# Moving the sample-token state update of the RWKV layer from VectorE to GpSimd, with the two reductions left on VectorE

A Trainium2 kernel in raw Bass, reviewed for correctness before it was run.

## The reference

~~~python
import jax
import jax.numpy as jnp
from jax import lax
import numpy as np
D_MODEL = 1024
BATCH = 1
SEQ = 256
DEPTH = 2
DEC_BATCH = 8
DEC_SEQ = 1
PAST_LEN = 2048
PAGE_SIZE = 128
N_MIXERS = 2
N_RWKV = (DEPTH + 1) // 2
N_MLA = DEPTH // 2
RW_HEAD = 64
RW_HEADS = D_MODEL // RW_HEAD
RW_DECAY_LORA = 64
RW_AAA_LORA = 64
RW_MV_LORA = 32
RW_GATE_LORA = 128
RW_GN_EPS = 64e-5
MLA_HEADS = 16
MLA_Q_LORA = 384
MLA_KV_LORA = 256
MLA_NOPE = 64
MLA_ROPE = 32
MLA_V = 64
MLA_SCALE = (MLA_NOPE + MLA_ROPE) ** -0.5
ROPE_THETA = 10000.0
Q_BLOCK = 128
PEER_HEADS = 8
PEER_N_KEYS = 128
PEER_N_EXPERTS = PEER_N_KEYS * PEER_N_KEYS
PEER_TOPK = 16
PEER_D_KEY = 256
PEER_BLOCK = 128
NORM_EPS = 1e-6
kernel_name = 'rwkv7_mla_peer_hybrid_step'
F32 = jnp.float32
def rms_norm(x, g):
    xf = x.astype(F32)
    y = xf * lax.rsqrt(jnp.mean(xf * xf, axis=-1, keepdims=True) + NORM_EPS)
    return y.astype(x.dtype) * g
def head_group_norm(y, w, b):
    B, T = y.shape[:2]
    yf = y.astype(F32)
    yc = yf - jnp.mean(yf, axis=-1, keepdims=True)
    var = jnp.mean(yc * yc, axis=-1, keepdims=True)
    yn = (yc * lax.rsqrt(var + RW_GN_EPS)).astype(y.dtype).reshape(B, T, D_MODEL)
    return yn * w + b
def wkv7_scan(r, decay, k, v, kk, a, s0):
    xs = tuple(jnp.moveaxis(t.astype(F32), 1, 0) for t in (r, decay, k, v, kk, a))
    def step(s, inp):
        r_t, w_t, k_t, v_t, kk_t, a_t = inp
        s_kk = jnp.einsum('bhvk,bhk->bhv', s, kk_t)
        s = (s * w_t[:, :, None, :]
             - s_kk[..., None] * (kk_t * a_t)[:, :, None, :]
             + v_t[..., None] * k_t[:, :, None, :])
        return s, jnp.einsum('bhvk,bhk->bhv', s, r_t)
    s, ys = lax.scan(step, s0.astype(F32), xs)
    return jnp.moveaxis(ys, 0, 1).astype(r.dtype), s.astype(s0.dtype)
def rwkv7_mix(h, shift_prev, wkv0, v_first, vres, mu, w_in, w0, w1, w2, a0, a1, a2,
              g1, g2, k_k, k_a, r_k, ln_w, ln_b, w_out):
    B, T, _ = h.shape
    prev = jnp.concatenate([shift_prev[:, None, :].astype(h.dtype), h[:, :-1]], axis=1)
    xx = prev - h
    xr, xw, xk, xv, xa, xg = [h + xx * mu[m] for m in range(6)]
    r, k, v = jnp.einsum('gbtd,gde->gbte', jnp.stack([xr, xk, xv]), w_in)
    w_log = -jax.nn.softplus(-(w0 + jnp.tanh(xw @ w1) @ w2).astype(F32)) - 0.5
    decay = jnp.exp(-jnp.exp(w_log))
    a = jax.nn.sigmoid(a0 + (xa @ a1) @ a2)
    g = jax.nn.sigmoid(xg @ g1) @ g2
    if vres is not None:
        v0, v1, v2 = vres
        v = v + (v_first - v) * jax.nn.sigmoid(v0 + (xv @ v1) @ v2)
    def heads(t):
        return t.reshape(B, T, RW_HEADS, RW_HEAD)
    kk = heads(k * k_k).astype(F32)
    kk = kk * lax.rsqrt(jnp.maximum(jnp.sum(kk * kk, axis=-1, keepdims=True), 1e-24))
    k = k * (1.0 + (a - 1.0) * k_a)
    r_h, k_h, v_h = heads(r), heads(k), heads(v)
    y, wkv = wkv7_scan(r_h, heads(decay), k_h, v_h, kk, heads(a), wkv0)
    y = head_group_norm(y, ln_w, ln_b)
    bonus = jnp.sum(r_h * k_h * r_k, axis=-1, keepdims=True) * v_h
    y = y + bonus.reshape(B, T, D_MODEL)
    return (y * g) @ w_out, v, h[:, -1], wkv
def rope_tables(pos):
    inv = ROPE_THETA ** (-jnp.arange(0, MLA_ROPE, 2, dtype=F32) / MLA_ROPE)
    ang = pos.astype(F32)[:, None] * inv[None, :]
    return jnp.cos(ang), jnp.sin(ang)
def apply_rope(x, cos, sin):
    half = x.shape[-1] // 2
    x1 = x[..., :half].astype(F32)
    x2 = x[..., half:].astype(F32)
    return jnp.concatenate([x1 * cos - x2 * sin, x2 * cos + x1 * sin], axis=-1).astype(x.dtype)
def split_kvb(w_kvb):
    w = w_kvb.reshape(MLA_KV_LORA, MLA_HEADS, MLA_NOPE + MLA_V)
    return w[..., :MLA_NOPE], w[..., MLA_NOPE:]
def mla_keys(ckv, w_uk, kn_nope):
    return rms_norm(jnp.einsum('...c,chd->...hd', ckv, w_uk), kn_nope)
def mla_scores(q_nope, q_pe, k_nope, k_pe):
    s = (jnp.einsum('bqhd,bkhd->bhqk', q_nope, k_nope)
         + jnp.einsum('bqhr,bkr->bhqk', q_pe, k_pe))
    return s.astype(F32) * MLA_SCALE
def mla_prompt_attention(q_nope, q_pe, k_nope, k_pe, v):
    B, S = q_nope.shape[:2]
    k_pos = jnp.arange(S)
    def block(start):
        qn = lax.dynamic_slice_in_dim(q_nope, start, Q_BLOCK, axis=1)
        qp = lax.dynamic_slice_in_dim(q_pe, start, Q_BLOCK, axis=1)
        s = mla_scores(qn, qp, k_nope, k_pe)
        q_pos = start + jnp.arange(Q_BLOCK)
        s = jnp.where(k_pos[None, :] <= q_pos[:, None], s, -jnp.inf)
        p = jax.nn.softmax(s, axis=-1)
        return jnp.einsum('bhqk,bkhv->bqhv', p.astype(v.dtype), v)
    o = lax.map(block, jnp.arange(0, S, Q_BLOCK))
    return jnp.moveaxis(o, 0, 1).reshape(B, S, MLA_HEADS, MLA_V)
def mla_sample_attention(q_nope, q_pe, ckv_new, k_nope_new, k_pe_new, pool_ckv, pool_kpe,
                         page_table, w_uk, w_uv, kn_nope):
    B, T = q_nope.shape[:2]
    def merge(carry, s, ckv):
        m, l, acc = carry
        m_new = jnp.maximum(m, jnp.max(s, axis=-1))
        corr = jnp.exp(m - m_new)
        p = jnp.exp(s - m_new[..., None])
        l = l * corr + jnp.sum(p, axis=-1)
        acc = acc * corr[..., None] + jnp.einsum('bhqk,bkc->bhqc', p, ckv.astype(F32))
        return (m_new, l, acc)
    def page_step(carry, p_idx):
        phys = page_table[:, p_idx]
        ckv = pool_ckv[phys]
        s = mla_scores(q_nope, q_pe, mla_keys(ckv, w_uk, kn_nope), pool_kpe[phys])
        return merge(carry, s, ckv), None
    init = (jnp.full((B, MLA_HEADS, T), -jnp.inf, F32),
            jnp.zeros((B, MLA_HEADS, T), F32),
            jnp.zeros((B, MLA_HEADS, T, MLA_KV_LORA), F32))
    carry, _ = lax.scan(page_step, init, jnp.arange(page_table.shape[1]))
    s = mla_scores(q_nope, q_pe, k_nope_new, k_pe_new)
    s = jnp.where(jnp.tril(jnp.ones((T, T), dtype=bool)), s, -jnp.inf)
    _, l, acc = merge(carry, s, ckv_new)
    o = jnp.einsum('bhqc,chv->bqhv', acc / l[..., None], w_uv.astype(F32))
    return o.astype(q_nope.dtype)
def mla_mix(h, cos, sin, past, w_in, q_norm, kv_norm, w_qb, w_kvb, qn_nope, qn_rope,
            kn_nope, kn_rope, w_out):
    B, T, _ = h.shape
    proj = h @ w_in
    cq = rms_norm(proj[..., :MLA_Q_LORA], q_norm)
    ckv = rms_norm(proj[..., MLA_Q_LORA:MLA_Q_LORA + MLA_KV_LORA], kv_norm)
    k_pe = apply_rope(rms_norm(proj[..., MLA_Q_LORA + MLA_KV_LORA:], kn_rope), cos, sin)
    q = (cq @ w_qb).reshape(B, T, MLA_HEADS, MLA_NOPE + MLA_ROPE)
    q_nope = rms_norm(q[..., :MLA_NOPE], qn_nope)
    q_pe = apply_rope(rms_norm(q[..., MLA_NOPE:], qn_rope), cos[:, None], sin[:, None])
    w_uk, w_uv = split_kvb(w_kvb)
    k_nope = mla_keys(ckv, w_uk, kn_nope)
    if past is None:
        v = jnp.einsum('btc,chv->bthv', ckv, w_uv)
        o = mla_prompt_attention(q_nope, q_pe, k_nope, k_pe, v)
    else:
        pool_ckv, pool_kpe, page_table = past
        o = mla_sample_attention(q_nope, q_pe, ckv, k_nope, k_pe, pool_ckv, pool_kpe,
                                 page_table, w_uk, w_uv, kn_nope)
    return o.reshape(B, T, MLA_HEADS * MLA_V) @ w_out, ckv, k_pe
def peer_ffn(x, w_q, sub_keys, u_tab, v_tab):
    shape = x.shape
    xt = x.reshape(-1, D_MODEL)
    n = xt.shape[0]
    n_pad = (-n) % PEER_BLOCK
    blocks = jnp.pad(xt, ((0, n_pad), (0, 0))).reshape(-1, PEER_BLOCK, D_MODEL)
    n_cand = PEER_TOPK * PEER_TOPK
    def block(xb):
        q = (xb @ w_q).reshape(PEER_BLOCK, PEER_HEADS, 2, PEER_D_KEY // 2)
        s = jnp.einsum('thcd,cnd->thcn', q, sub_keys).astype(F32)
        s1, i1 = lax.top_k(s[:, :, 0], PEER_TOPK)
        s2, i2 = lax.top_k(s[:, :, 1], PEER_TOPK)
        cand_s = (s1[..., :, None] + s2[..., None, :]).reshape(PEER_BLOCK, PEER_HEADS, n_cand)
        cand_e = (i1[..., :, None] * PEER_N_KEYS + i2[..., None, :]).reshape(PEER_BLOCK, PEER_HEADS, n_cand)
        top_s, top_pos = lax.top_k(cand_s, PEER_TOPK)
        experts = jnp.take_along_axis(cand_e, top_pos, axis=-1)
        gate = jax.nn.softmax(top_s, axis=-1)
        act = jax.nn.gelu(jnp.einsum('thkd,td->thk', u_tab[experts], xb).astype(F32))
        return jnp.einsum('thk,thkd->td', (gate * act).astype(xb.dtype), v_tab[experts])
    y = lax.map(block, blocks).reshape(-1, D_MODEL)[:n]
    return y.reshape(shape)
def setup_inputs(seed: int = 0) -> dict:
    key = jax.random.key(seed)
    keys = iter(jax.random.split(key, 64))
    def nrm(shape, scale):
        return jax.random.normal(next(keys), shape, F32) * scale
    def gain(shape):
        return 1.0 + nrm(shape, 0.02)
    D = D_MODEL
    n_pages = PAST_LEN // PAGE_SIZE
    n_used = DEC_BATCH * n_pages
    n_pool = (5 * n_used + 3) // 4
    page_table = jax.random.permutation(next(keys), n_pool)[:n_used].reshape(DEC_BATCH, n_pages).astype(jnp.int32)
    nv = max(N_RWKV - 1, 0)
    return {
        'x_prompt': nrm((BATCH, SEQ, D), 1.0),
        'x_sample': nrm((DEC_BATCH, DEC_SEQ, D), 1.0),
        'cache_ckv': nrm((N_MLA, n_pool, PAGE_SIZE, MLA_KV_LORA), 1.0),
        'cache_kpe': nrm((N_MLA, n_pool, PAGE_SIZE, MLA_ROPE), 1.0),
        'page_table': page_table,
        'state_wkv': nrm((N_RWKV, DEC_BATCH, RW_HEADS, RW_HEAD, RW_HEAD), 0.3),
        'state_shift': nrm((N_RWKV, DEC_BATCH, D), 1.0),
        'norm_mix': gain((DEPTH, D)),
        'norm_ffn': gain((DEPTH, D)),
        'rw_mu': jax.random.uniform(next(keys), (N_RWKV, 6, D), F32),
        'rw_w_in': nrm((N_RWKV, 3, D, D), D ** -0.5),
        'rw_w0': nrm((N_RWKV, D), 0.5),
        'rw_w1': nrm((N_RWKV, D, RW_DECAY_LORA), D ** -0.5),
        'rw_w2': nrm((N_RWKV, RW_DECAY_LORA, D), 0.5 * RW_DECAY_LORA ** -0.5),
        'rw_a0': nrm((N_RWKV, D), 0.5),
        'rw_a1': nrm((N_RWKV, D, RW_AAA_LORA), D ** -0.5),
        'rw_a2': nrm((N_RWKV, RW_AAA_LORA, D), RW_AAA_LORA ** -0.5),
        'rw_v0': nrm((nv, D), 0.5),
        'rw_v1': nrm((nv, D, RW_MV_LORA), D ** -0.5),
        'rw_v2': nrm((nv, RW_MV_LORA, D), RW_MV_LORA ** -0.5),
        'rw_g1': nrm((N_RWKV, D, RW_GATE_LORA), D ** -0.5),
        'rw_g2': nrm((N_RWKV, RW_GATE_LORA, D), RW_GATE_LORA ** -0.5),
        'rw_k_k': 1.0 + nrm((N_RWKV, D), 0.1),
        'rw_k_a': 1.0 + nrm((N_RWKV, D), 0.1),
        'rw_r_k': nrm((N_RWKV, RW_HEADS, RW_HEAD), 0.1),
        'rw_ln_w': gain((N_RWKV, D)),
        'rw_ln_b': nrm((N_RWKV, D), 0.02),
        'rw_w_out': nrm((N_RWKV, D, D), D ** -0.5),
        'mla_w_in': nrm((N_MLA, D, MLA_Q_LORA + MLA_KV_LORA + MLA_ROPE), D ** -0.5),
        'mla_q_norm': gain((N_MLA, MLA_Q_LORA)),
        'mla_kv_norm': gain((N_MLA, MLA_KV_LORA)),
        'mla_w_qb': nrm((N_MLA, MLA_Q_LORA, MLA_HEADS * (MLA_NOPE + MLA_ROPE)), MLA_Q_LORA ** -0.5),
        'mla_w_kvb': nrm((N_MLA, MLA_KV_LORA, MLA_HEADS * (MLA_NOPE + MLA_V)), MLA_KV_LORA ** -0.5),
        'mla_qn_nope': gain((N_MLA, MLA_NOPE)),
        'mla_qn_rope': gain((N_MLA, MLA_ROPE)),
        'mla_kn_nope': gain((N_MLA, MLA_NOPE)),
        'mla_kn_rope': gain((N_MLA, MLA_ROPE)),
        'mla_w_out': nrm((N_MLA, MLA_HEADS * MLA_V, D), (MLA_HEADS * MLA_V) ** -0.5),
        'peer_w_q': nrm((DEPTH, D, PEER_HEADS * PEER_D_KEY), D ** -0.5),
        'peer_sub_keys': nrm((DEPTH, 2, PEER_N_KEYS, PEER_D_KEY // 2), (PEER_D_KEY // 2) ** -0.5),
        'peer_u': nrm((DEPTH, PEER_N_EXPERTS, D), D ** -0.5),
        'peer_v': nrm((DEPTH, PEER_N_EXPERTS, D), 0.2),
    }
def reference(x_prompt, x_sample, cache_ckv, cache_kpe, page_table, state_wkv, state_shift,
              norm_mix, norm_ffn,
              rw_mu, rw_w_in, rw_w0, rw_w1, rw_w2, rw_a0, rw_a1, rw_a2, rw_v0, rw_v1, rw_v2,
              rw_g1, rw_g2, rw_k_k, rw_k_a, rw_r_k, rw_ln_w, rw_ln_b, rw_w_out,
              mla_w_in, mla_q_norm, mla_kv_norm, mla_w_qb, mla_w_kvb, mla_qn_nope, mla_qn_rope,
              mla_kn_nope, mla_kn_rope, mla_w_out,
              peer_w_q, peer_sub_keys, peer_u, peer_v):
    def trunk(x, pos, shift_init, wkv_init, past):
        cos, sin = rope_tables(pos)
        v_first = None
        shifts, wkvs, ckvs, kpes = [], [], [], []
        for i in range(DEPTH):
            j = i // N_MIXERS
            h = rms_norm(x, norm_mix[i])
            if i % N_MIXERS == 0:
                vres = None if j == 0 else (rw_v0[j - 1], rw_v1[j - 1], rw_v2[j - 1])
                out, v, s_last, wkv_last = rwkv7_mix(
                    h, shift_init[j], wkv_init[j], v_first, vres, rw_mu[j], rw_w_in[j],
                    rw_w0[j], rw_w1[j], rw_w2[j], rw_a0[j], rw_a1[j], rw_a2[j],
                    rw_g1[j], rw_g2[j], rw_k_k[j], rw_k_a[j], rw_r_k[j],
                    rw_ln_w[j], rw_ln_b[j], rw_w_out[j])
                if j == 0:
                    v_first = v
                shifts.append(s_last)
                wkvs.append(wkv_last)
            else:
                layer_past = None if past is None else (past[0][j], past[1][j], past[2])
                out, ckv, kpe = mla_mix(
                    h, cos, sin, layer_past, mla_w_in[j], mla_q_norm[j], mla_kv_norm[j],
                    mla_w_qb[j], mla_w_kvb[j], mla_qn_nope[j], mla_qn_rope[j],
                    mla_kn_nope[j], mla_kn_rope[j], mla_w_out[j])
                ckvs.append(ckv)
                kpes.append(kpe)
            x = x + out
            x = x + peer_ffn(rms_norm(x, norm_ffn[i]), peer_w_q[i], peer_sub_keys[i],
                             peer_u[i], peer_v[i])
        return x, jnp.stack(ckvs), jnp.stack(kpes), jnp.stack(wkvs), jnp.stack(shifts)
    b_p, s_p = x_prompt.shape[:2]
    shift0 = jnp.zeros((N_RWKV, b_p, D_MODEL), x_prompt.dtype)
    wkv0 = jnp.zeros((N_RWKV, b_p, RW_HEADS, RW_HEAD, RW_HEAD), state_wkv.dtype)
    y_prompt, ckv_prompt, kpe_prompt, wkv_prompt, shift_prompt = trunk(
        x_prompt, jnp.arange(s_p), shift0, wkv0, None)
    past_len = page_table.shape[1] * cache_ckv.shape[2]
    pos_sample = past_len + jnp.arange(x_sample.shape[1])
    y_sample, ckv_sample, kpe_sample, wkv_sample, shift_sample = trunk(
        x_sample, pos_sample, state_shift, state_wkv, (cache_ckv, cache_kpe, page_table))
    return (y_prompt, y_sample, ckv_prompt, kpe_prompt, wkv_prompt, shift_prompt,
            ckv_sample, kpe_sample, wkv_sample, shift_sample)
_drawn_inputs = setup_inputs
def setup_inputs(seed=0):
    import zlib
    import numpy as np
    out = dict(_drawn_inputs(seed))
    spreads = {}
    factors = {'cache_kpe': 3.03,
     'norm_ffn': 2.852,
     'rw_k_k': 2.955,
     'rw_ln_w': 3.205,
     'rw_ln_b': 3.047,
     'mla_q_norm': 8.0,
     'mla_kv_norm': 2.756,
     'mla_qn_nope': 8.0,
     'mla_qn_rope': 30.09,
     'mla_kn_nope': 8.0}
    for name, (base, spread) in spreads.items():
        noise = np.random.default_rng([zlib.crc32(name.encode()), seed]).standard_normal(out[name].shape)
        drawn = base * np.exp(spread * noise) if base else spread * noise
        out[name] = jnp.asarray(drawn.astype(out[name].dtype))
    for name, factor in factors.items():
        out[name] = (out[name] * factor).astype(out[name].dtype)
    return out
~~~

## The kernel before

This version passed the check below.

Parts that the change does not touch are left out, as marked.

~~~python
from contextlib import ExitStack
import numpy as np
import concourse.bass as bass
from concourse import mybir
F32 = mybir.dt.float32
F32R = mybir.dt.float32r
BF16 = mybir.dt.bfloat16
I32 = mybir.dt.int32
U32 = mybir.dt.uint32
ALU = mybir.AluOpType
ACT = mybir.ActivationFunctionType
AX = mybir.AxisListType
P = 128
D = 1024
DC = D // P
NP_ = 256
NS = 8
T = NP_ + NS
HEADS = 16
CH = 64
NCH = NP_ // CH
QL, KVL, ROPE = 384, 256, 32
QC = QL // P
SCALE = (64 + 32) ** -0.5
EPS = 1e-6
GN_EPS = 64e-5
NPAGE = 16
PAGES = NS * NPAGE
POOL = (5 * PAGES + 3) // 4
NSLOT = 16
POOL_SLOTS = range(1, NSLOT - 1, 2)
PH = 8
TOPK = 16
TT = [(0, 128), (128, 128), (256, 8)]
NEG = -1e30
VERY_NEG = -3e38
RING = 8
TILES = {}
# ... lines 39 to 44 left out
NTILES = _n
assert NTILES % RING == 0
GR = 2
HALF = P // 2
NG = HALF // GR
OHT = 8
OHS = 3
VECS = ["norm_mix0", "norm_mix1", "norm_ffn0", "norm_ffn1", "mu0", "mu1", "mu2", "mu3", "mu4", "mu5",
        "w0", "a0", "k_k", "k_a", "r_k", "ln_w", "ln_b"]
VCOL = {n: i * DC for i, n in enumerate(VECS)}
# ... lines 55 to 57 left out
NV = VCOL["kn_rope"] + 1
CONSTS = ["ident", "ones", "bd64", "bd32", "rot", "iota", "stack", "half0", "half1", "quar0", "quar1", "quar2", "quar3"]
CCOL = {n: i * P for i, n in enumerate(CONSTS)}
CCOL["amask"] = len(CONSTS) * P
NCONST = (len(CONSTS) + 3) * P
WMASKS = ["strict", "incl"] + [f"level{i}" for i in range(6)]
# ... lines 64 to 103 left out
def build(nc, x_t, shift_t, vecs, consts, wmasks, rope, wstream, sub_keys, mla_w, page_table, cache_t, cache_n,
          state, y_out, ckv_out, kpe_out, wkv_p_out, shift_out, wkv_s_out):
    ctx = ExitStack()
    with ctx:
        def sb(name, cols, dt=F32):
            return ctx.enter_context(nc.sbuf_tensor(name, [P, cols], dt))
        def sem(name):
            return ctx.enter_context(nc.semaphore(name))
        ARENA = 35240
# ... lines 113 to 124 left out
        ps = ctx.enter_context(nc.psum_tensor("ps", [P, 8, 512], F32))
        scr_in = nc.dram_tensor("scr_in", [6, NS, D], F32).ap()
        scr_y = nc.dram_tensor("scr_y", [NS, D], F32).ap()
# ... lines 128 to 181 left out
        NTl = [NTl0, NTl1]
        q4 = lambda a: a.rearrange("p (q n) -> p q n", q=4)
        mis = mix[1].rearrange("p c t -> p (c t)")
        Vrow = mis[:, 0:256].rearrange("p (j h v) -> p j h v", j=2, h=2)
        Pst = mis[:, 256:256 + 512].rearrange("p (c v) -> p c v", c=DC)
        st_q = [k_t.rearrange("p c t -> p (c t)")[:, i * D:(i + 1) * D].rearrange("p (v k) -> p v k", v=16) for i in range(2)]
        vflat = hbuf
        st_tmp = vflat[:, 0:D].rearrange("p (v k) -> p v k", v=16)
        skk = rsb[:, 0:16]
        y_smp = rsb[:, 64:128]
        top[0] = rw_top
        rows_sb = [A(2 * D)[0:NS, :], A(2 * D)[0:NS, :], Rb.rearrange("p c t -> p (c t)")[0:NS, :]]
        top[0] = 0
        G = arena[:, 0:HALF * T].rearrange("p (n t) -> p n t", n=HALF)
# ... lines 196 to 208 left out
        PASSES = ((0, 0), (0, 1), (1, 0))
# ... lines 210 to 219 left out
        S = A(3 * 16 * P, 3, 16, P)
# ... lines 221 to 233 left out
        qb = [A(T), A(T)]
        key_of = lambda i, k, nt: i16f[0:nt, i].rearrange("p (h two) k -> p h two k", two=2)[:, :, k, :
                                                          ].unsqueeze(2).broadcast_to([nt, PH, TOPK, TOPK])
        eq_rows = lambda e, nt: e[0:nt].rearrange("p h (a b) -> p h a b", a=TOPK)
        EQ_JOBS = ((0, 0), (0, 1), (1, 0), (1, 1))
        idx = idxb[:, :].rearrange("p (k t) -> p k t", k=3)
# ... lines 240 to 268 left out
        NPG = PAGES * HEADS
        SN = A(2 * NPG, PAGES, 2 * HEADS)
        SS = A(NPG, PAGES, HEADS)
# ... lines 272 to 276 left out
        PR = rs8.rearrange("p c t -> p (c t)")[:, 0:NPG].rearrange("p (g h) -> p g h", h=HEADS)
# ... lines 278 to 286 left out
        pg_half = [a[:, :].rearrange("p (g c n) -> p g c n", g=4, c=2) for a in (pg_hi, pg_lo)]
        ptab = ctx.enter_context(nc.sbuf_tensor("ptab", [1, PAGES], I32))
        consts_in = sem("consts_in")
        slot_in = [sem(f"slot_in{i}") for i in range(RING)]
        tile_used = sem("tile_used")
        bank_free = [sem(f"bank_free{i}") for i in range(8)]
        for_act = sem("for_act")
        for_dve = sem("for_dve")
        dve_step = sem("dve_step")
        act_step = sem("act_step")
        sq_ready = sem("sq_ready")
        rsq_in = sem("rsq_in")
        rsq_out = sem("rsq_out")
        xn_ready = sem("xn_ready")
        mix_ready = sem("mix_ready")
        lora_ready = sem("lora_ready")
        stat_ready = sem("stat_ready")
        proj_copied = sem("proj_copied")
        smp_ready = sem("smp_ready")
        smp_rows = sem("smp_rows")
        smp_out = sem("smp_out")
        smp_back = sem("smp_back")
        st_in = [sem(f"st_in{i}") for i in range(2)]
        st_done = sem("st_done")
        st_out = sem("st_out")
        ysm_out = sem("ysm_out")
        ysm_back = sem("ysm_back")
        ysm_T = sem("ysm_T")
        ld_scaled = sem("ld_scaled")
        cum_ready = sem("cum_ready")
        e_ready = sem("e_ready")
        ops_ready = sem("ops_ready")
        rows_act = sem("rows_act")
        rows_dve = sem("rows_dve")
        nt_ready = sem("nt_ready")
        lt_ready = sem("lt_ready")
        z_ready = sem("z_ready")
        x_ready = sem("x_ready")
        xt_ready = sem("xt_ready")
        rhs_ready = sem("rhs_ready")
        nwu_ready = sem("nwu_ready")
        ab_ready = sem("ab_ready")
        pair_done = sem("pair_done")
        state_ready = sem("state_ready")
        y_ready = sem("y_ready")
        yg_ready = sem("yg_ready")
        x_added = sem("x_added")
        q_copied = sem("q_copied")
        s_copied = sem("s_copied")
# ... lines 336 to 391 left out
        def _(sp):
# ... lines 393 to 402 left out
            with sp.Fori(1, NTILES // RING) as rnd:
                for n in range(RING):
                    sp.wait_ge(tile_used, rnd * RING + (n + 1 - RING))
                    sp.dma_start(ring[:, n * D:(n + 1) * D],
                                 wstream[bass.ds(rnd * RING + n, 1), :, :].rearrange("o p n -> (o p) n")
                                 ).then_inc(slot_in[n], 16)
        @block.gpsimd
        def _(pool):
            w = Seen(pool)
            def gate_rows(layer):
                for j, (i, k) in enumerate(EQ_JOBS):
                    w.next(eq_made)
                    nc.gpsimd.tensor_tensor(eq_rows(eqs[j % 2], P), eq_rows(eqs[j % 2], P), key_of(i, k, P), ALU.mult
                                            ).then_inc(eq_keys, 1)
                for hf in range(2):
                    sets0 = (2 * layer + hf) * (T // OHT)
                    with pool.Fori(0, T // OHT // OHS) as it:
                        for st in range(OHS):
                            pool.wait_ge(oh2_made, it * OHS + (sets0 + st + 1))
                            nc.gpsimd.tensor_tensor(
                                oh2g[st][:, 2], oh2[st], idxh[:, 4, bass.ds(it * (OHT * OHS) + st * OHT, OHT)
                                                              ].unsqueeze(1).broadcast_to([P, HALF, OHT]), ALU.mult
                                ).then_inc(oh_ready, 1)
            w.next(xn_ready)
            pool.dma_start(shift_out, xn[:, :, NP_ - 1:T]).then_inc(shift_sent, 16)
            for g in range(3):
                pool.wait_ge(smp_rows, 4 * (g + 1))
                pool.dma_start(scr_in[2 * g:2 * g + 2].rearrange("j b n -> b j n"),
                               rows_sb[g].rearrange("b (j n) -> b j n", j=2)).then_inc(smp_out, 16)
            pool.wait_ge(smp_out, 48)
            for j in range(6):
                pool.dma_start(smp_row[:, j, :], scr_in[j].rearrange("b (h v) -> (b h) v", h=HEADS)
                               ).then_inc(smp_back, 16)
            pool.wait_ge(ops_ready, 1)
            for qd in range(4):
                if qd >= 2:
                    pool.wait_ge(st_out, 16 * (qd - 1))
                pool.dma_start(st_q[qd % 2].rearrange("p v k -> p (v k)"), state[:, qd * D:(qd + 1) * D]).then_inc(st_in[qd % 2], 16)
                if qd >= 1:
                    pool.wait_ge(st_done, qd)
                    pool.dma_start(wkv_s_out[:, (qd - 1) * D:qd * D],
                                   st_q[(qd - 1) % 2].rearrange("p v k -> p (v k)")).then_inc(st_out, 16)
            pool.wait_ge(st_done, 4)
            pool.dma_start(wkv_s_out[:, 3 * D:4 * D], st_q[1].rearrange("p v k -> p (v k)")).then_inc(st_out, 16)
            pool.dma_start(scr_y.rearrange("b (h v) -> (b h) v", h=HEADS), y_smp).then_inc(ysm_out, 16)
            pool.wait_ge(ysm_out, 16)
            pool.dma_start(rows_sb[0][:, 0:D], scr_y).then_inc(ysm_back, 16)
            pool.wait_ge(state_ready, NCH)
            pool.dma_start(wkv_p_out, Pst).then_inc(wkv_sent, 16)
            pool.wait_ge(st_out, 64)
            gate_rows(0)
            pool.wait_ge(x_added, 2)
            pool.dma_start(arena[:, 0:2 * 2 * D + DC * KVL], mla_w).then_inc(mla_in, 16)
            pool.dma_start(cs.rearrange("p a b -> p (a b)"), rope.rearrange("p a b -> p (a b)")).then_inc(mla_in, 16)
            pool.wait_ge(kp_ready, 1)
            pool.dma_start(ckv_out, ckv).then_inc(lat_sent, 16)
            pool.dma_start(kpe_out, kp[0:ROPE, :]).then_inc(lat_sent, 16)
            pool.wait_ge(qp_ready, 1)
            for n in range(4):
                page(pool, cache_t, n, cpT[n].rearrange("p a b -> p (a b)"), page_in[n])
            with pool.Fori(1, PAGES // 4) as it:
                for n in range(4):
                    pool.wait_ge(page_used, it * 4 + (n - 3))
                    page(pool, cache_t, it * 4 + n, cpT[n].rearrange("p a b -> p (a b)"), page_in[n])
            for n in POOL_SLOTS:
                page(pool, cache_n, n, cpN[n], natp_in[n])
# ... lines 469 to 480 left out
        def _(pe):
# ... lines 482 to 538 left out
            def experts(layer, hf):
# ... lines 540 to 542 left out
                with pe.Fori(0, T // OHT // OHS) as it:
                    for st in range(OHS):
                        pe.wait_ge(bank_free[st], it + free0[st])
                        pe.wait_ge(oh_ready, it * OHS + (sets0 + st + 1))
                        pe.wait_ge(oh1_made, it * OHS + (sets0 + st + 1))
                        for u in range(OHT):
                            for n in range(3):
                                last = mm(ps[:, st, u * HALF:(u + 1) * HALF], oh1[st][:, :, u], oh2g[st][:, n, :, u],
                                          n == 0, n == 2)
                        last.then_inc(oh_used, 1)
# ... lines 553 to 599 left out
            for name, src, rows in [("w2", lw, 64), ("a2", la, 64), ("g2", lg, 128)]:
                w.next(lora_ready)
                wt = tile(TILES[name])
                for o in range(DC):
                    take(o % 4)
                    last = mm(ps[:, o % 4, 0:T], wt[0:rows, o, :], src[0:rows, :])
                    last.then_inc(tile_used if o == DC - 1 else for_act, 1)
            w.next(stat_ready)
            group_sums(tmp_t, DC, C("bd64"))
# ... lines 609 to 619 left out
            for c in range(DC):
# ... lines 621 to 691 left out
                BK = BKrow.rearrange("p (i j h k) -> p i j h k", i=2, j=2, h=2)
# ... lines 693 to 857 left out
            with pe.Fori(0, NS // 2) as it:
                for r in range(2):
                    pe.wait_ge(bank_free[r], it + base[r])
                    for p in range(NPAGE):
                        n = r * NPAGE + p
                        pe.wait_ge(natp_in[n % NSLOT], it * (16 * 2 * NPAGE // NSLOT) + 16 * (n // NSLOT + 1))
                        pe.wait_ge(bank_free[2 + r], it + base[2 + r]) if p == 0 else None
                        for c in range(2):
                            last = mm(ps[:, 2 * c + r, 0:16], cpN[n % NSLOT][:, c * P:(c + 1) * P],
# ... lines 867 to 885 left out
        def _(dve):
            w = Seen(dve)
            v = nc.vector
            steps = [0]
            def own(ins):
                steps[0] += 1
                ins.then_inc(dve_step, 1)
                dve.wait_ge(dve_step, steps[0])
            def tell(*sems):
                for s in sems:
# ... lines 896 to 916 left out
            def residual(first):
                for o in range(DC):
                    dve.wait_ge(tile_used, first + o + 1)
                    own(tt(xT[:, o, :], ps[:, o % 4, 0:T], xT[:, o, :], ALU.add))
                    tell(bank_free[o % 4])
# ... lines 922 to 947 left out
            def gates():
                for i, (t0, nt) in enumerate(TT):
                    own(v.tensor_copy(i16f[0:nt, i], i16u[0:nt, i]))
                    best, pos = ts16[0:nt, i], posu[0:nt, i].rearrange("p h k -> p (h k)")
                    own(v.tensor_copy(smax[0:nt, i], best[:, :, 0:1]))
                    tt(best, best, smax[0:nt, i].broadcast_to([nt, PH, TOPK]), ALU.subtract).then_inc(gate_in, 1)
                    v.tensor_scalar(abu[0:nt, i, 0, :], pos, 4, None, ALU.logical_shift_right)
                    own(v.tensor_scalar(abu[0:nt, i, 1, :], pos, 15, None, ALU.bitwise_and))
                    own(v.tensor_copy(abf[0:nt, i], abu[0:nt, i]))
                def one_hot(e, i, k, nt):
                    return tt(e[0:nt].rearrange("p h (a b) -> p (h a) b", a=TOPK),
                              abf[0:nt, i, k, :].unsqueeze(2).broadcast_to([nt, P, TOPK]),
                              C("iota")[0:nt, 0:TOPK].unsqueeze(1).broadcast_to([nt, P, TOPK]), ALU.is_equal)
                def take(e, i, k, nt):
                    own(v.tensor_reduce(sel[0:nt, i, k, :], e[0:nt].rearrange("p h (a b) -> p (h a) b", a=TOPK), AX.X,
                                        ALU.add))
                def start(j):
# ... lines 965 to 982 left out
                for i, (t0, nt) in enumerate(TT):
                    w.next(gate_exp)
                    best, sums = ts16[0:nt, i], smax[0:nt, i]
                    own(v.tensor_reduce(sums.rearrange("p h o -> p (h o)"), best, AX.X, ALU.add))
                    own(v.reciprocal(sums, sums))
                    tt(sel[0:nt, i, 2, :].rearrange("p (h k) -> p h k", h=PH), best,
                       sums.broadcast_to([nt, PH, TOPK]), ALU.mult).then_inc(sel_ready, 1)
                    w.next(sel_ready)
            def peer(layer):
# ... lines 992 to 1001 left out
                own(v.tensor_copy(idxh[:, 0:3, :], idx))
                own(tt(rest, idx[:, 2, :], idxh[:, 2, :], ALU.subtract))
                own(v.tensor_copy(idxh[:, 3, :], rest))
                own(tt(rest, rest, idxh[:, 3, :], ALU.subtract))
                v.tensor_copy(idxh[:, 4, :], rest)
                own(v.tensor_copy(keys8, C("iota").unsqueeze(2).broadcast_to([P, P, OHT])))
                tell(idx_ready)
                w.next(xhi_ready)
                own(tt(x_lo[:, :], xnbuf[:, :], x_hi[:, :].bitcast(F32), ALU.subtract))
                for hf in range(2):
                    experts(layer, hf)
                dve.wait_ge(bank_free[7], marks[2 * layer + 1][7] + 2 * NG)
                tell(x_added)
            def experts(layer, hf):
                k = 2 * layer + hf
                sets0 = k * (T // OHT) + OHS * k
                with dve.Fori(0, T // OHT // OHS) as it:
                    for st in range(OHS):
                        these = lambda lo, n: idxh[:, lo:lo + n, bass.ds(it * (OHT * OHS) + st * OHT, OHT)]
                        dve.wait_ge(oh_used, it * OHS + (sets0 + st + 1))
                        tt(oh2[st], keys8[:, hf * HALF:(hf + 1) * HALF, :], these(1, 1).broadcast_to([P, HALF, OHT]),
                           ALU.is_equal).then_inc(oh2_made, 1)
                        tt(oh1[st], keys8, these(0, 1).broadcast_to([P, P, OHT]), ALU.is_equal)
                        dve.wait_ge(oh2_made, it * OHS + (k * (T // OHT) + st + 1))
                        tt(oh2g[st][:, 0:2], oh2[st].unsqueeze(1).broadcast_to([P, 2, HALF, OHT]),
                           these(2, 2).unsqueeze(2).broadcast_to([P, 2, HALF, OHT]), ALU.mult).then_inc(oh1_made, 1)
                base = marks[k]
                for b in range(OHS):
                    dve.wait_ge(bank_free[b], base[b])
                t0 = TILES[f"peer{layer}"] + 2 * HALF * hf
                fd = for_dve_before[k] = w.count(for_dve)
                def lower(at, u, it=0):
                    n = t0 + at + u
                    dve.wait_ge(hi_ready, it * 8 + (k * 4 * NG + at + u + 1))
                    s4 = (at + u) % 4
                    tt(w_half[1][s4], slot(n).rearrange("p c m -> p (c m)"), w_half[0][s4].bitcast(F32),
                       ALU.subtract).then_inc(tile_used, 1)
                def gate(g, it=0):
                    for u in range(GR):
                        b = 2 * (g % 2) + u
                        dve.wait_ge(bank_free[b], it + (base[b] + g // 2 + 1))
                        last = tt(hg[:, b, :], hg[:, b, :],
                                  G[:, bass.ds(it * (2 * GR) + (g * GR + u), 1), :].rearrange("p o t -> p (o t)"),
                                  ALU.mult)
                    last.then_inc(gated, 1)
                def hidden_lower(g, it=0):
                    dve.wait_ge(hhi_ready, it * 2 + (k * NG + g + 1))
                    two = slice(g % 2 * GR, g % 2 * GR + GR)
                    tt(h_half[1][:, two, :], hg[:, two, :], h_half[0][:, two, :].bitcast(F32), ALU.subtract
                       ).then_inc(h_ready, 1)
                def add(g, chunks, it=0):
                    for c in chunks:
                        dve.wait_ge(for_dve, it * 16 + (fd + DC * g + c + 1))
                        tt(xT[:, c, :], ps[:, 4 + c % 4, 0:T], xT[:, c, :], ALU.add).then_inc(bank_free[4 + c % 4], 1)
                for at in (0, 2):
# ... lines 1057 to 1059 left out
                for u in range(GR):
                    lower(4, u)
                hidden_lower(0)
                with dve.Fori(0, NG // 2 - 1) as it:
                    for g in range(2):
                        add(g, (0,), it)
                        gate(g + 1, it)
                        add(g, (1, 2), it)
                        lower(4 * g + 6, 0, it)
                        add(g, (3, 4), it)
                        lower(4 * g + 6, 1, it)
                        add(g, (5,), it)
                        hidden_lower(g + 1, it)
                        add(g, (6, 7), it)
                        lower(4 * g + 8, 0, it)
                        lower(4 * g + 8, 1, it)
                add(NG - 2, range(4))
                gate(NG - 1)
                add(NG - 2, range(4, 8))
                hidden_lower(NG - 1)
                lower(4 * NG - 2, 0)
                lower(4 * NG - 2, 1)
                add(NG - 1, range(8))
                w.passed(for_dve, DC * NG)
            def sample_quarter(qd):
                st = st_q[qd % 2]
                rr, kr, vr_, kkr, br, dr = (smp_row[:, j, :] for j in range(6))
                row = lambda x: x.unsqueeze(1).broadcast_to([P, 16, 64])
                col = lambda x: x.unsqueeze(2).broadcast_to([P, 16, 64])
                dve.wait_ge(st_in[qd % 2], 16 * (qd // 2 + 1))
                own(tt(st_tmp, st, row(kkr), ALU.mult))
                own(v.tensor_reduce(skk, st_tmp, AX.X, ALU.add))
                own(tt(st, st, row(dr), ALU.mult))
                own(tt(st_tmp, col(skk), row(br), ALU.mult))
                own(tt(st, st, st_tmp, ALU.subtract))
                own(tt(st_tmp, col(vr_[:, 16 * qd:16 * qd + 16]), row(kr), ALU.mult))
                own(tt(st, st, st_tmp, ALU.add))
                own(tt(st_tmp, st, row(rr), ALU.mult))
                v.tensor_reduce(y_smp[:, 16 * qd:16 * qd + 16], st_tmp, AX.X, ALU.add).then_inc(st_done, 1)
                w.next(st_done)
            dve.wait_ge(consts_in, 16 * 7)
            row_norm("norm_mix0")
            tt(xx[:, :, 1:NP_], xn[:, :, 0:NP_ - 1], xn[:, :, 1:NP_], ALU.subtract)
            v.tensor_scalar(xx[:, :, 0:1], xn[:, :, 0:1], -1.0, None, ALU.mult)
            own(tt(xx[:, :, NP_:T], shift_sb, xn[:, :, NP_:T], ALU.subtract))
            users = [TILES["r"] + 8, TILES["k"] + 8, TILES["v"] + 8, TILES["w1"] + 1, TILES["a1"] + 1]
            for m, mu in enumerate([0, 2, 3, 1, 4, 5]):
                if m >= 2:
                    dve.wait_ge(tile_used, users[m - 2])
                for c in range(DC):
                    last = v.scalar_tensor_tensor(mix[m % 2][:, c, :], xx[:, c, :], V(f"mu{mu}", c), xn[:, c, :],
                                                  ALU.mult, ALU.add)
                last.then_inc(mix_ready, 1)
            w.next(proj_copied)
            v.tensor_scalar(ld_t, ld_t, -float(np.exp(-0.5)), None, ALU.mult).then_inc(ld_scaled, 1)
            own(tt(kk_t, k_t, vb("k_k"), ALU.mult))
            tt(tmp_t, kk_t, kk_t, ALU.mult).then_inc(stat_ready, 1)
            own(v.scalar_tensor_tensor(bon_t, a_t, -1.0, vb("k_a"), ALU.add, ALU.mult))
            own(v.scalar_tensor_tensor(k_t, bon_t, 1.0, k_t, ALU.add, ALU.mult))
            take_sums(DC, lambda i: v.tensor_scalar(bon_t[:, i, :], ps[:, i, 0:T], 1e-24, None, ALU.max))
            root(bon_t)
            own(tt(kk_t, kk_t, bon_t, ALU.mult))
            own(tt(a_t, a_t, kk_t, ALU.mult))
            own(tt(tmp_t, r_t, k_t, ALU.mult))
            tt(tmp_t, tmp_t, vb("r_k"), ALU.mult).then_inc(stat_ready, 1)
            for j, src in enumerate([r_t, k_t, v_t, kk_t, a_t]):
                last = v.tensor_copy(smp[:, j, :, :], src[:, :, NP_:T])
            own(last)
            w.next(smp_decay)
            tell(smp_ready)
            src = ld_t[:, :, 0:NP_]
            for lev in range(6):
                n = 1 << lev
                dst = cum[lev % 2]
                s4 = src.rearrange("p c (g t) -> p c g t", t=CH)
                d4 = dst.rearrange("p c (g t) -> p c g t", t=CH)
                v.tensor_copy(d4[:, :, :, 0:n], s4[:, :, :, 0:n])
                own(tt(d4[:, :, :, n:CH], s4[:, :, :, n:CH], s4[:, :, :, 0:CH - n], ALU.add))
                src = dst
            take_sums(DC, lambda i: tt(bon_t[:, i, :], ps[:, i, 0:T], v_t[:, i, :], ALU.mult))
            tt(Kb, cum[1], ld_t[:, :, 0:NP_], ALU.subtract).then_inc(cum_ready, 1)
            w.next(e_ready)
            own(v.tensor_copy(lam, Rb.rearrange("p c (g t) -> p c g t", t=CH)[:, :, :, CH - 1]))
            tt(Rb, Rb, r_t[:, :, 0:NP_], ALU.mult)
            tt(Kb, Kb, kk_t[:, :, 0:NP_], ALU.mult)
            own(tt(kb, Bb, k_t[:, :, 0:NP_], ALU.mult))
            tt(Bb, Bb, a_t[:, :, 0:NP_], ALU.mult).then_inc(ops_ready, 1)
            w.next(ops_ready)
            dve.wait_ge(smp_back, 16 * 6)
            def mask(m):
                return wm[:, m, :].unsqueeze(1).broadcast_to([P, 4, P])
            def mask2(m):
                return wm[:, m, :].unsqueeze(1).unsqueeze(1).broadcast_to([P, 2, 2, P])
            for c in range(DC):
                w.next(for_dve)
                own(v.tensor_copy(BKrow, ps[:, 1, :]))
                tell(rows_dve, bank_free[1])
                w.next(for_dve, 2)
                two = lambda x: x.rearrange("p (h n) -> p h n", h=2)
                own(v.tensor_copy(two(LT), ps[:, 2:4, 0:256]))
                hj = lambda x: x.rearrange("p (h j n) -> p h j n", h=2, j=2)
                hp = lambda x: x.rearrange("p h (j n) -> p h j n", j=2)
                tt(q4(NTl[0]), q4(LT), mask(2), ALU.mult).then_inc(nt_ready, 1)
                own(tt(hj(MTm), hp(ps[:, 2:4, 256:512]), mask2(0), ALU.mult))
                tell(bank_free[2], bank_free[3])
                tt(q4(NTl[1]), q4(LT), mask(3), ALU.mult).then_inc(nt_ready, 1)
                w.next(for_dve, 2)
                own(tt(hj(ArbT), hp(ps[:, 4:6, 0:256]), mask2(1), ALU.mult))
                own(tt(hj(ArkT), hp(ps[:, 4:6, 256:512]), mask2(1), ALU.mult))
                tell(ab_ready, bank_free[4], bank_free[5])
                for lev in range(6):
                    w.next(for_dve)
                    own(v.tensor_copy(XTs, ps[:, 3, :]))
                    tell(xt_ready)
                    if lev + 2 < 6:
                        tt(q4(NTl[lev % 2]), q4(LT), mask(2 + lev + 2), ALU.mult).then_inc(nt_ready, 1)
                tell(bank_free[3])
                if c % 2 == 1:
                    sample_quarter(c // 2)
                w.next(for_dve)
                own(tt(Rb[:, c, :], ps[:, 1, 0:NP_], Rb[:, c, :], ALU.add))
                own(v.tensor_copy(y_t[:, c, 0:NP_], ps[:, 4, 0:NP_]))
                for half in range(2):
                    pick = lambda x: x.rearrange("p (j f) k -> p j f k", f=2)[:, :, half, :]
                    own(tt(pick(ETi[:, c]), ps[:, 5 + half, 0:P].rearrange("p (j k) -> p j k", j=2),
                           C("stack")[:, 0:64].unsqueeze(1).broadcast_to([P, 2, 64]), ALU.add))
                    own(v.tensor_copy(pick(Hk[:, c]), ps[:, 5 + half, 256:256 + P].rearrange("p (j k) -> p j k", j=2)))
                tell(bank_free[1], bank_free[4], bank_free[5], bank_free[6], pair_done)
            lamb = lambda cc, rows=slice(0, P): lam[rows, :, cc].unsqueeze(2).broadcast_to([rows.stop - rows.start, DC, 64])
            tt(Pst, Hk[:, :, 0, :], lamb(0), ALU.mult).then_inc(state_ready, 1)
            w.next(state_ready)
            for cc in range(1, NCH):
                cols = slice(cc * 64, cc * 64 + 64)
                for h in range(2):
                    w.next(for_dve)
                    pr = slice(64 * h, 64 * h + 64)
                    own(tt(y_t[pr, :, cols], ps[pr, h, :].rearrange("p (c v) -> p c v", c=DC), y_t[pr, :, cols], ALU.add))
                    tell(bank_free[h])
                w.next(for_dve, 2)
                for h in range(2):
                    pr = slice(64 * h, 64 * h + 64)
                    own(tt(Pst[pr], ps[pr, 2 + h, :].rearrange("p (c v) -> p c v", c=DC), Hk[pr, :, cc, :], ALU.add))
                    tell(bank_free[2 + h])
# ... lines 1203 to 1206 left out
            tell(bank_free[4], stat_ready)
            take_sums(DC, lambda i: v.scalar_tensor_tensor(y_t[:, i, :], ps[:, i, 0:T], -1.0 / 64, y_t[:, i, :],
                                                           ALU.mult, ALU.add))
            tt(tmp_t, y_t, y_t, ALU.mult).then_inc(stat_ready, 1)
            take_sums(DC, lambda i: v.tensor_scalar(kk_t[:, i, :], ps[:, i, 0:T], 1.0 / 64, GN_EPS, ALU.mult, ALU.add))
            root(kk_t)
            own(tt(y_t, y_t, kk_t, ALU.mult))
# ... lines 1214 to 1231 left out
            tell(lat_ready)
            dve.wait_ge(mla_in, 32)
            w.next(for_dve)
            own(tt(sqb[:, 0, :], ps[:, 3, 0:T], cs[:, 1, :], ALU.mult))
# ... lines 1236 to 1240 left out
            for x, n, gain, size in ((qn, DC, "qn_nope", 64), (kn, DC, "kn_nope", 64), (qr, 4, "qn_rope", 32)):
                tt(sqb[:, 0:n, :], x, x, ALU.mult).then_inc(stat_ready, 1)
                take_sums(n, lambda i: v.tensor_scalar(rs8[:, i, :], ps[:, i, 0:T], 1.0 / size, EPS, ALU.mult, ALU.add))
                root(rs8[:, 0:n, :])
                own(v.scalar_tensor_tensor(x, x, V(gain), rs8[:, 0:n, :], ALU.mult, ALU.mult))
            tell(heads_ready)
            both = lambda x: x.unsqueeze(1).broadcast_to([P, 4, T])
            take_sums(4, lambda i: tt(sqb[:, i, :], ps[:, i, 0:T], cs[:, 1, :], ALU.mult))
            own(tt(qr, qr, both(cs[:, 0, :]), ALU.mult))
            own(tt(qr, qr, sqb[:, 0:4, :], ALU.add))
# ... lines 1251 to 1257 left out
            for i in range(HEADS + 1):
                if i < HEADS:
# ... lines 1260 to 1264 left out
                    tell(bank_free[s])
                    v.tensor_reduce(mxl[s][:, 0:1], Sm[s][:, 0:P], AX.X, ALU.max)
                    own(v.tensor_reduce(mxl[s][:, 1:2], Sm[s][:, P:3 * P], AX.X, ALU.max))
                    v.tensor_scalar(mxl[s][:, 2:4], mxl[s][:, 0:2], -1.0, None, ALU.mult).then_inc(neg_ready, 1)
                if i >= 1:
# ... lines 1270 to 1278 left out
            tt(prodn, qs, ks, ALU.mult)
            tt(prodr, rs_, kps.unsqueeze(1).broadcast_to([P, 4, NS]), ALU.mult)
            for h in range(2):
                v.tensor_scalar(qgm[:, :, h, :], qs, V("kn_nope"), C(f"half{h}", 1), ALU.mult, ALU.mult)
# ... lines 1283 to 1295 left out
            w.next(ukhi_ready)
            own(tt(uk_half[1], w_uk, uk_half[0].bitcast(F32), ALU.subtract))
            tell(uk_ready)
            dve.sem_inc(sqp_used, 2)
            base = marks["pages"]
            def page_lower(n, it=0):
                dve.wait_ge(pghi_ready, it * 4 + (n + 1))
                tt(pg_half[1][:, n % 4], cpT[n % 4][:, 0:2, :], pg_half[0][:, n % 4].bitcast(F32), ALU.subtract
                   ).then_inc(pg_ready, 1)
            def page_sums(n, it):
                b = 2 * (n % 2)
                at = it * 4 + n
                dve.wait_ge(bank_free[b], it * 2 + (base[b] + n // 2 + 1))
                v.tensor_reduce(SS[:, bass.ds(at, 1), :].rearrange("p o h -> p (o h)"),
                                sqp[n % 2].rearrange("p (h d) -> p h d", h=HEADS), AX.X, ALU.add).then_inc(sqp_used, 1)
                dve.wait_ge(page_used, it * 4 + (n + 1))
                v.tensor_copy(SN[:, bass.ds(at, 1), :].rearrange("p o h -> p (o h)"), ps[:, 4 + n % 2, 0:32]
                              ).then_inc(bank_free[4 + n % 2], 1)
# ... lines 1314 to 1319 left out
            for n in range(4):
                if n < 2:
                    page_lower(n + 2, PAGES // 4 - 1)
                page_sums(n, PAGES // 4 - 1)
            dve.wait_ge(bank_free[5], base[5] + PAGES // 2)
            own(v.tensor_scalar(SS, SS, 1.0 / 64, EPS, ALU.mult, ALU.add))
            root(SS)
# ... lines 1327 to 1350 left out
            with dve.Fori(0, NS // 2) as it:
                for r in range(2):
                    dve.wait_ge(natp_used, it * 32 + 16 * (r + 1))
                    for c in range(2):
                        v.tensor_copy(accT[:, c, bass.ds(it * 2 + r, 1), :].rearrange("p o h -> p (o h)"),
# ... lines 1356 to 1372 left out
        def _(act):
            w = Seen(act)
            steps = [0]
            def own(ins):
                steps[0] += 1
                ins.then_inc(act_step, 1)
                act.wait_ge(act_step, steps[0])
            def fn(out, in_, func=ACT.Copy, **kw):
                return nc.scalar.activation(out, in_, func, **kw)
# ... lines 1382 to 1416 left out
            def experts(layer, hf):
                k = 2 * layer + hf
                sets0 = k * (T // OHT) + OHS * (k + 1)
                with act.Fori(0, T // OHT // OHS) as it:
                    for st in range(OHS):
                        act.wait_ge(oh_used, it * OHS + (sets0 + st + 1))
                        fn(G[:, :, bass.ds(it * (OHT * OHS) + st * OHT, OHT)],
                           ps[:, st, :].rearrange("p (t n) -> p n t", t=OHT)).then_inc(bank_free[st], 1)
                t0 = TILES[f"peer{layer}"] + 2 * HALF * hf
                fa, fd = w.count(for_act), for_dve_before[k]
# ... lines 1427 to 1602 left out
def kernel(**inputs):
# ... lines 1604 to 1637 left out
    for n, rep in (("mla_qn_nope", 2), ("mla_qn_rope", 4), ("mla_kn_nope", 2), ("mla_kn_rope", 4)):
        vecs.append(np.tile(f[n][0], rep)[:, None])
# ... lines 1640 to 1642 left out
    w_in = np.concatenate([w_in[:, :QL + KVL], np.tile(w_in[:, QL + KVL:], (1, 4))], 1)
# ... lines 1644 to 1660 left out
    cache_t = con(np.concatenate([ckv_pool.transpose(0, 2, 1).reshape(POOL, 2, P, P).transpose(0, 2, 1, 3),
                                  np.tile(f["cache_kpe"][0].transpose(0, 2, 1), (1, 4, 1))[:, :, None, :]], 2)
# ... lines 1663 to 1672 left out
    for n, a in ins.items():
        arrays[f"in_{n}"] = a
        args.append(nc.dram_tensor(f"in_{n}", a.shape, mybir.dt.from_np(a.dtype), kind="ExternalInput").ap())
    for n, shape in outs.items():
        args.append(nc.dram_tensor(f"out_{n}", shape, F32, kind="ExternalOutput").ap())
# ... lines 1678 to 1690 left out
~~~

## The change

The decode-state update for the eight sample tokens took nine VectorE instructions per state quarter in the middle of the chunked-scan pair loop. The change gives the elementwise multiplies, adds and subtracts to the mostly idle GpSimd engine. VectorE keeps only the two free-axis sums per quarter, one per pair `c`. Four new semaphores (`st_step`, `st_kk`, `st_sum`, `st_rr`) carry the handshake, and the state loads and stores are reordered around the new GpSimd loop.

~~~diff
--- before.py
+++ after.py
@@ -307,8 +307,12 @@
         smp_out = sem("smp_out")
         smp_back = sem("smp_back")
         st_in = [sem(f"st_in{i}") for i in range(2)]
         st_done = sem("st_done")
+        st_step = sem("st_step")
+        st_kk = sem("st_kk")
+        st_sum = sem("st_sum")
+        st_rr = sem("st_rr")
         st_out = sem("st_out")
         ysm_out = sem("ysm_out")
         ysm_back = sem("ysm_back")
         ysm_T = sem("ysm_T")
@@ -433,16 +437,44 @@
             for j in range(6):
                 pool.dma_start(smp_row[:, j, :], scr_in[j].rearrange("b (h v) -> (b h) v", h=HEADS)
                                ).then_inc(smp_back, 16)
             pool.wait_ge(ops_ready, 1)
-            for qd in range(4):
-                if qd >= 2:
-                    pool.wait_ge(st_out, 16 * (qd - 1))
-                pool.dma_start(st_q[qd % 2].rearrange("p v k -> p (v k)"), state[:, qd * D:(qd + 1) * D]).then_inc(st_in[qd % 2], 16)
+            pool.wait_ge(smp_back, 16 * 6)
+            steps = [0]
+            def own(ins):
+                steps[0] += 1
+                ins.then_inc(st_step, 1)
+                pool.wait_ge(st_step, steps[0])
+            def sample_quarter(qd):
+                st = st_q[qd % 2]
+                rr, kr, vr_, kkr, br, dr = (smp_row[:, j, :] for j in range(6))
+                row = lambda x: x.unsqueeze(1).broadcast_to([P, 16, 64])
+                col = lambda x: x.unsqueeze(2).broadcast_to([P, 16, 64])
+                g = nc.gpsimd
+                pool.wait_ge(st_in[qd % 2], 16 * (qd // 2 + 1))
                 if qd >= 1:
                     pool.wait_ge(st_done, qd)
-                    pool.dma_start(wkv_s_out[:, (qd - 1) * D:qd * D],
-                                   st_q[(qd - 1) % 2].rearrange("p v k -> p (v k)")).then_inc(st_out, 16)
+                g.tensor_tensor(st_tmp, st, row(kkr), ALU.mult).then_inc(st_kk, 1)
+                own(g.tensor_tensor(st, st, row(dr), ALU.mult))
+                pool.wait_ge(st_sum, qd + 1)
+                own(g.tensor_tensor(st_tmp, col(skk), row(br), ALU.mult))
+                own(g.tensor_tensor(st, st, st_tmp, ALU.subtract))
+                own(g.tensor_tensor(st_tmp, col(vr_[:, 16 * qd:16 * qd + 16]), row(kr), ALU.mult))
+                own(g.tensor_tensor(st, st, st_tmp, ALU.add))
+                g.tensor_tensor(st_tmp, st, row(rr), ALU.mult).then_inc(st_rr, 1)
+            def state_in(qd):
+                pool.dma_start(st_q[qd % 2].rearrange("p v k -> p (v k)"), state[:, qd * D:(qd + 1) * D]).then_inc(st_in[qd % 2], 16)
+            state_in(0)
+            state_in(1)
+            for qd in range(4):
+                sample_quarter(qd)
+                pool.wait_ge(st_rr, qd + 1)
+                if 1 <= qd <= 2:
+                    pool.wait_ge(st_out, 16 * qd)
+                    state_in(qd + 1)
+                if qd < 3:
+                    pool.dma_start(wkv_s_out[:, qd * D:(qd + 1) * D],
+                                   st_q[qd % 2].rearrange("p v k -> p (v k)")).then_inc(st_out, 16)
             pool.wait_ge(st_done, 4)
             pool.dma_start(wkv_s_out[:, 3 * D:4 * D], st_q[1].rearrange("p v k -> p (v k)")).then_inc(st_out, 16)
             pool.dma_start(scr_y.rearrange("b (h v) -> (b h) v", h=HEADS), y_smp).then_inc(ysm_out, 16)
             pool.wait_ge(ysm_out, 16)
@@ -1080,24 +1112,16 @@
                 lower(4 * NG - 2, 0)
                 lower(4 * NG - 2, 1)
                 add(NG - 1, range(8))
                 w.passed(for_dve, DC * NG)
-            def sample_quarter(qd):
-                st = st_q[qd % 2]
-                rr, kr, vr_, kkr, br, dr = (smp_row[:, j, :] for j in range(6))
-                row = lambda x: x.unsqueeze(1).broadcast_to([P, 16, 64])
-                col = lambda x: x.unsqueeze(2).broadcast_to([P, 16, 64])
-                dve.wait_ge(st_in[qd % 2], 16 * (qd // 2 + 1))
-                own(tt(st_tmp, st, row(kkr), ALU.mult))
-                own(v.tensor_reduce(skk, st_tmp, AX.X, ALU.add))
-                own(tt(st, st, row(dr), ALU.mult))
-                own(tt(st_tmp, col(skk), row(br), ALU.mult))
-                own(tt(st, st, st_tmp, ALU.subtract))
-                own(tt(st_tmp, col(vr_[:, 16 * qd:16 * qd + 16]), row(kr), ALU.mult))
-                own(tt(st, st, st_tmp, ALU.add))
-                own(tt(st_tmp, st, row(rr), ALU.mult))
-                v.tensor_reduce(y_smp[:, 16 * qd:16 * qd + 16], st_tmp, AX.X, ALU.add).then_inc(st_done, 1)
-                w.next(st_done)
+            def sample_sums(c):
+                qd = c // 2
+                if c % 2 == 0:
+                    w.next(st_kk)
+                    v.tensor_reduce(skk, st_tmp, AX.X, ALU.add).then_inc(st_sum, 1)
+                else:
+                    w.next(st_rr)
+                    v.tensor_reduce(y_smp[:, 16 * qd:16 * qd + 16], st_tmp, AX.X, ALU.add).then_inc(st_done, 1)
             dve.wait_ge(consts_in, 16 * 7)
             row_norm("norm_mix0")
             tt(xx[:, :, 1:NP_], xn[:, :, 0:NP_ - 1], xn[:, :, 1:NP_], ALU.subtract)
             v.tensor_scalar(xx[:, :, 0:1], xn[:, :, 0:1], -1.0, None, ALU.mult)
@@ -1144,9 +1168,8 @@
             tt(Kb, Kb, kk_t[:, :, 0:NP_], ALU.mult)
             own(tt(kb, Bb, k_t[:, :, 0:NP_], ALU.mult))
             tt(Bb, Bb, a_t[:, :, 0:NP_], ALU.mult).then_inc(ops_ready, 1)
             w.next(ops_ready)
-            dve.wait_ge(smp_back, 16 * 6)
             def mask(m):
                 return wm[:, m, :].unsqueeze(1).broadcast_to([P, 4, P])
             def mask2(m):
                 return wm[:, m, :].unsqueeze(1).unsqueeze(1).broadcast_to([P, 2, 2, P])
@@ -1173,10 +1196,9 @@
                     tell(xt_ready)
                     if lev + 2 < 6:
                         tt(q4(NTl[lev % 2]), q4(LT), mask(2 + lev + 2), ALU.mult).then_inc(nt_ready, 1)
                 tell(bank_free[3])
-                if c % 2 == 1:
-                    sample_quarter(c // 2)
+                sample_sums(c)
                 w.next(for_dve)
                 own(tt(Rb[:, c, :], ps[:, 1, 0:NP_], Rb[:, c, :], ALU.add))
                 own(v.tensor_copy(y_t[:, c, 0:NP_], ps[:, 4, 0:NP_]))
                 for half in range(2):
~~~

## The check

The check is the build for the chip, then a run in the instruction-level simulator with its race detector on. The run must end, and the outputs must be finite and agree with the reference within bounds. The ways it can end:

A. it passes
B. a data race: two accesses to the same memory (SBUF, PSUM or DRAM) that nothing orders, a PSUM bank conflict among them
C. a semaphore race: a wait that different increments can meet, or an increment or clear that is not ordered with a wait and can change what the wait sees
D. deadlock or hang: instructions wait on each other for ever, whether the build finds the cycle, the simulator stops, or the run times out
E. NaN or inf turns up in an output or on the way
F. wrong values: finite, but they differ from the reference by more than the check allows
G. a read of memory that was never written or still holds another tile's data, or an access out of bounds
H. the build refuses the kernel: no space, an operand or instruction that the hardware rules do not allow, or a check of the builder such as low-precision accumulation
I. the chip stops the program with an error

## The review, before the run

**Least trusted: `st` at the head of each quarter.** GpSimd issues `g.tensor_tensor(st_tmp, st, row(kkr), ALU.mult).then_inc(st_kk, 1)`. The next instruction is `own(g.tensor_tensor(st, st, row(dr), ALU.mult))`.
- The first reads all 1024 columns of `st`; the second overwrites them.
- GpSimd does not wait on `st_kk` between the two. The `own` wait comes after the overwrite, and `st_sum` is waited on later still.
- The old code had `own(...)` on the first multiply, so the read had finished before the write began.
- By the Trainium skill's GPSIMD Engine Reference, each core serves its own 16 partitions and starts the next instruction after finishing its share. Values on silicon should therefore survive.
- A detector that accepts only a completion wait as order would report a write-after-read race.
- The unchanged code hints at that rule. In the operand block, `tt(Rb, Rb, r_t...)` and `tt(Kb, Kb, kk_t...)` go unwaited. `own(v.tensor_copy(lam, Rb...))` and `own(tt(kb, Bb, k_t...))` are waited on, and each is followed by an overwrite of what it read. No unwaited same-engine write-after-read appears in the visible code.
- A `pool.wait_ge(st_kk, qd + 1)` between the two would close it.

**`st_tmp` (hbuf).**
- GpSimd's product reaches VectorE through `st_kk`. The sum returns through `st_sum`, and only then is `st_tmp` rewritten.
- The last product goes out through `st_rr`. The next quarter waits for `st_done >= qd` before writing. Safe.
- The first write now comes soon after `ops_ready`, earlier than before. Other uses of `hbuf` are not shown; anything finished before `ops_ready` is ordered.

**`skk`, `y_smp`.** VectorE writes `skk`, and GpSimd reads it after `st_sum`. VectorE's next write of it follows `st_kk` of the next quarter. `y_smp` is stored after `st_done >= 4`. Safe.

**State buffers.**
- Loads 0 and 1 follow `ops_ready`, as before.
- Store 0 follows `st_rr >= 1`.
- Load 2 follows `st_out >= 16`, when only store 0 has been issued.
- Load 3 follows `st_out >= 32`, when only stores 0 and 1 have been issued.
- Store 3 brings `st_out` to 64, the value waited on later.
- `st_in[0]` and `st_in[1]` each reach 32, matching `16 * (qd // 2 + 1)`.

**Removed `smp_back` wait on VectorE.**
- `smp_row` is now read only by GpSimd, which waits for 96.
- `rows_sb` may overlay pair buffers. However, `rows_sb[2]` is `Rb`, which is refilled before `e_ready`. The passing version must already order that refill after the `smp_out` transfers, so VectorE inherits that order.
- Later reuse of `smp_row` follows VectorE's `st_rr` wait at `c = 7`.

**Counts and deadlock.**
- `st_kk`, `st_sum`, `st_rr` and `st_done` each get four increments.
- VectorE waits for `st_kk` at c = 0, 2, 4, 6 and for `st_rr` at c = 1, 3, 5, 7.
- Before `st_kk` 1, GpSimd needs only `ops_ready`, `smp_back` and `st_in[0]`. Before `st_kk` 2 it needs `st_done` 1 from c = 1. No cycle.
- `st_step` rises by five per quarter, and each increment is waited on at once.

**Late reuse of `rows_sb[0]`.** The `scr_y` reload still follows `st_done >= 4`, signalled at the same VectorE position in `c = 7`. Unchanged.

**Build and numerics.**
- Operands are fp32 SBUF views starting at partition 0, with no PSUM. GpSimd already runs broadcast `tensor_tensor`; `col(...)` adds an innermost step of zero.
- Four more semaphores should fit, though part of the list is not shown.
- The arithmetic order is the same, so values should match.

Every cross-engine handoff closes. The unwaited overwrite of `st` does not.

A 0.42, B 0.49, C 0.02, D 0.02, E 0.01, F 0.01, G 0.01, H 0.02, I 0.00.

Forecast: B.

## The result

The version passed the check. It also gave the right result on a Trainium2 chip.

## An earlier try

An earlier version of this change failed with a semaphore race:

~~~text
SemaphoreRace: Pool (I-217) waits for semaphore $141 st_out >= 16, which can be met by Pool (I-198) (incremented it to 16) and also by Pool (I-215) (incremented it to 32): on hardware the wait may pass after either.
~~~

From that version to this one:

~~~diff
--- before.py
+++ after.py
@@ -462,24 +462,24 @@
                 own(g.tensor_tensor(st, st, st_tmp, ALU.add))
                 g.tensor_tensor(st_tmp, st, row(rr), ALU.mult).then_inc(st_rr, 1)
             def state_in(qd):
                 pool.dma_start(st_q[qd % 2].rearrange("p v k -> p (v k)"), state[:, qd * D:(qd + 1) * D]).then_inc(st_in[qd % 2], 16)
             state_in(0)
             state_in(1)
             for qd in range(4):
                 sample_quarter(qd)
                 pool.wait_ge(st_rr, qd + 1)
+                if 1 <= qd <= 2:
+                    pool.wait_ge(st_out, 16 * qd)
+                    state_in(qd + 1)
                 if qd < 3:
                     pool.dma_start(wkv_s_out[:, qd * D:(qd + 1) * D],
                                    st_q[qd % 2].rearrange("p v k -> p (v k)")).then_inc(st_out, 16)
-                if 1 <= qd <= 2:
-                    pool.wait_ge(st_out, 16 * qd)
-                    state_in(qd + 1)
             pool.wait_ge(st_done, 4)
             pool.dma_start(wkv_s_out[:, 3 * D:4 * D], st_q[1].rearrange("p v k -> p (v k)")).then_inc(st_out, 16)
             pool.dma_start(scr_y.rearrange("b (h v) -> (b h) v", h=HEADS), y_smp).then_inc(ysm_out, 16)
             pool.wait_ge(ysm_out, 16)
             pool.dma_start(rows_sb[0][:, 0:D], scr_y).then_inc(ysm_back, 16)
             pool.wait_ge(state_ready, NCH)
             pool.dma_start(wkv_p_out, Pst).then_inc(wkv_sent, 16)
             pool.wait_ge(st_out, 64)
             gate_rows(0)
~~~

## Which parts matter

Each of these was run through the same check:

- the change without its part at lines 437 to 444 (from `for qd in range(4):`) of the kernel before: deadlocked ("DeadlockException: Deadlock detected! / simulate(): machine quiescent with 14 timeline(s) still parked — deadlock: /   core 0 I-11583: parked on SemWait { wait: SyncWait { sync_type: semaphore, id: 118, ant_name: Some("for_act"), wait_mode: sem_ge_imm, wait_value: Some(48), wait_reg: None }, receive_overhead_ns: 8 }")

## Why

**State stores and loads: `st_q[0]`, `st_q[1]`, `st_out`.** An earlier try decides this place.
- That try issued the store of quarter `qd` and then ran `pool.wait_ge(st_out, 16 * qd)`. The value 16 is waited for only at `qd = 1`, when stores 0 and 1 had both been issued and could both be in flight.
- The tool named both increments: "incremented it to 16" and "incremented it to 32".
- The Trainium skill's "DMA: Bandwidth & Descriptors" says completion is not FIFO per issuing engine, and that two in-flight DMAs sharing a semaphore can satisfy a wait together. Load 2 could then be issued while store 0 was still in flight.
- The passing version puts the wait and `state_in(qd + 1)` before the store. At `qd = 1` only store 0 can have raised `st_out`. At `qd = 2` the wait for 32 needs stores 0 and 1 in full, and nothing later is issued. Store 3 brings the total to the 64 waited for later.

**The handshake.**
- `st_kk`, `st_sum`, `st_rr` and `st_done` each get four increments. VectorE consumes `st_kk` at `c = 0, 2, 4, 6` and `st_rr` at `c = 1, 3, 5, 7`.
- Code order on VectorE is `st_kk` wait, `st_sum`, then in the next pair `st_rr` wait, `st_done`. GpSimd signals `st_kk`, waits for `st_sum`, signals `st_rr`, and waits for `st_done` in the next quarter. Each wait needs only a signal already reachable on the other engine.
- The run without the GpSimd part leaves no increment of `st_kk`, so VectorE stops in pair 0 at `w.next(st_kk)`. The restored loop waits on `st_done`, whose increment stands after that point. That run deadlocked. The printed line names a dependent wait on `for_act`; the root at `st_kk` is read from the code.

**Scratch `st_tmp` and `skk`.**
- `pool.wait_ge(st_sum, qd + 1)` holds GpSimd until VectorE has reduced the first product.
- `pool.wait_ge(st_done, qd)` holds the next quarter until VectorE has reduced the last one. Without it, GpSimd could rewrite `st_tmp` under the reduction (not run).
- `skk` is rewritten only after the next `st_kk`, which GpSimd signals after its waited read of `skk`.

**Dependent GpSimd instructions.** Five `own(...)` calls per quarter, 20 in all, wait for completion wherever the next steps read `st` or `st_tmp`.

**The unwaited overwrite of `st`.**
- `g.tensor_tensor(st_tmp, st, row(kkr), ALU.mult)` reads `st`, and the next instruction on the same queue writes `st`, with no wait between.
- Both cover the same partitions, so each core reads its own rows before it overwrites them. No other core is involved.
- The check accepted this, and the chip run gave the right result.

**`smp_row`.** Its reader moved to GpSimd, and the wait moved with it: `pool.wait_ge(smp_back, 16 * 6)`.

**Not settled.** No run shows by which rule the detector accepts a same-queue overwrite after a read. No run isolates the dropped `smp_back` wait on VectorE. The lines that order the refill of `Rb` against GpSimd's transfers are left out above; only the pass and the chip run speak for them.

## On a chip

The chip run already gave the right result, but one good run does not prove every timing. The overwrite of `st` has no completion wait and rests on each Q7 core finishing its share of one instruction before it starts the next, as the Trainium skill's "GPSIMD Engine Reference" states; the other dependences inside the new GpSimd loop rest on semaphore waits in the code.

## The review in hindsight

The forecast of B was wrong. The deciding step was "A detector that accepts only a completion wait as order would report a write-after-read race." No tool message or page states that rule.

The review then took the kernel's habit for evidence: "The unchanged code hints at that rule." The old `own(...)` on the first multiply was needed anyway, because the next VectorE instruction, the `tensor_reduce`, read `st_tmp`. Its presence therefore says nothing about whether an overwrite of `st` needs a wait. That no unwaited overwrite appears in the visible code does not by itself show a requirement.

In the prefix-sum loop, `v.tensor_copy(d4[:, :, :, 0:n], s4[:, :, :, 0:n])` has no wait of its own and the next level reads its result; only the instruction behind it is waited on. So the passing kernel already leaned on instructions of one queue completing in order, on VectorE at least, though there a completion wait on the later instruction stands in between. The review's own argument, that each core finishes its share first, pointed to safety on the chip.

The runs show no fault in the rest. In particular, it worked out that load 2 waits "when only store 0 has been issued", which is the very point at which the earlier try failed.

## What to carry to other kernels

When stores share one completion semaphore, list which of them have been issued at each wait. Check that the wait asks for the full total of those; if it does not, move it ahead of the later stores or give each store in flight its own semaphore. When arithmetic moves to another engine, write out the increments and waits of each new semaphore on both sides in code order. For an overwrite that follows a read on the same queue and the same partitions, find what orders it before calling it a race or calling it safe.
